# A change to a kernel

A Trainium2 kernel in raw Bass. Each change is traced through the code before it is run; then its result is given, and at the end why.

## The inputs

From the reference program:

~~~python
D_MODEL = 1024
BATCH = 1
SEQ = 512
DEPTH = 2
GRID_W = 64
CTX_LEN = 256
EPS = 1e-6
F_MIN = 1e-6
A_HEAD_DIM = 128
A_HEADS = D_MODEL // (2 * A_HEAD_DIM)
A_WIDTH = A_HEADS * A_HEAD_DIM
HGRN_CHUNK = 64
B_GROUPS = 4
B_WIDTH = D_MODEL - A_WIDTH
B_GROUP_DIM = B_WIDTH // B_GROUPS
B_CHUNK = 128
EV_IN = 5 * A_WIDTH + 2 * B_WIDTH
C_WIDTH = D_MODEL // 4
C_GROUPS = 4
C_GROUP_DIM = C_WIDTH // C_GROUPS
MLA_V_DIM = 128
MLA_HEADS = (D_MODEL - C_WIDTH) // MLA_V_DIM
MLA_NOPE = 128
MLA_ROPE = 64
MLA_QK = MLA_NOPE + MLA_ROPE
Q_LORA = 384
KV_LORA = 256
OD_IN = C_WIDTH + Q_LORA + KV_LORA + MLA_ROPE
ROPE_THETA = 10000.0
ATTN_BLOCK = 128
D_FF = 2816
CONV_W = 3
HEAD_DIM = 64
MIX_WIDTH = D_MODEL
A_HEADS_2 = MIX_WIDTH // 2 // HEAD_DIM
A_PATTERNS = ((128, 1), (512, 4), (2048, 16))
B_HEADS = MIX_WIDTH // 2 // (2 * HEAD_DIM)
C_HEADS = MIX_WIDTH // HEAD_DIM
C_KV_HEADS = C_HEADS // 4
C_HALF_WINDOW = 128
Q_BLOCK = 128
A_WIDTH_2 = A_HEADS_2 * HEAD_DIM
def setup_inputs(seed=0):
    out = dict(first_inputs(seed))
    for name, value in second_inputs(seed + 1).items():
        if name != "x":
            out[name + "_2"] = value
    return out
def setup_inputs(seed=0):
    import zlib
    import numpy as np
    out = dict(_drawn_inputs(seed))
    spreads = {}
    factors = {'ctx': 6.542,
     'norm_mix_w': 7.765,
     'norm_ffn_w': 6.514,
     'ev_onorm_w': 8.0,
     'ev_vnorm_w': 8.0,
     'ev_bs': 3.59,
     'od_qa_norm_w': 8.0,
     'od_w_qb': 2.852,
     'od_kva_norm_w': 8.0,
     'od_q_norm_w': 8.0,
     'od_k_norm_w': 8.0,
     'ffn_conv_b': 8.0,
     'ada_b_2': 4.487,
     'norm_g_2': 5.438,
     'diff_lq1_2': 8.0,
     'diff_lk1_2': 8.0,
     'diff_lq2_2': 8.0,
     'diff_lk2_2': 8.0,
     'diff_subln_g_2': 8.0,
     'c_sink_2': 5.434}
    for name, (base, spread) in spreads.items():
        noise = np.random.default_rng([zlib.crc32(name.encode()), seed]).standard_normal(out[name].shape)
        drawn = base * np.exp(spread * noise) if base else spread * noise
        out[name] = jnp.asarray(drawn.astype(out[name].dtype))
    for name, factor in factors.items():
        out[name] = (out[name] * factor).astype(out[name].dtype)
    return out
~~~

## The kernel

This version passes the check below. Parts that the changes do not touch are left out, as marked.

~~~python
from contextlib import ExitStack
import itertools
import numpy as np
import concourse.bass as bass
from concourse import mybir
F32 = mybir.dt.float32
F32R = mybir.dt.float32r
U32 = mybir.dt.uint32
ALU = mybir.AluOpType
ACT = mybir.ActivationFunctionType
AX = mybir.AxisListType
P = 128
D = 1024
KT = D // P
S = 512
CTX = 256
T = S + CTX
# ... lines 18 to 22 left out
HEADS_M = 6
# ... lines 24 to 29 left out
LQ, LK, LD = NL, NL + 1, NL + 2
# ... lines 31 to 43 left out
    at, out = 0, {}
# ... lines 45 to 56 left out
LATER = dict(up0=(0, 20), up1=(20, 8))
LATER_PER, LATER_FIRST = 4, 16
SPLIT = dict(
    win0=(10, D), win1=(10, D), wmlp=(8, D), wout0=(8, D), up0=(2 * FT, D), down0=(FT, D), winM=(8, D), qb=(9, 3 * P), kvb=(6, 4 * P), woutM=(8, D),
    up1=(2 * FT, D), down1=(FT, D), winE=(32, D), woutE=(8, D), winC=(20, D), woutC=(8, D),
)
SPLIT_BEFORE, _n = {}, 0
for _name, (_k, _) in SPLIT.items():
# ... lines 65 to 72 left out
LAST_SUM = dict(
    win0=lambda k: 2 * k + 1 if k < 6 else 14 + 2 * (k - 7), win1=lambda k: 2 * k + 1 if k < 6 else 14 + 2 * (k - 7),
    wmlp=lambda k: (1, 3, 6, 6, 9, 9, 11, 13)[k], wout0=lambda k: 2 * k + 1, winM=lambda k: k if k < 5 else 2 * k - 4, qb=lambda k: k, kvb=lambda k: 7 * (k // 2) + (6 if k % 2 else 3),
    woutM=lambda k: k, winE=lambda k: k, woutE=lambda k: 2 * (k - 3) + 1 if k < 6 else k, winC=lambda k: k, woutC=lambda k: k,
)
SUMS = dict(
# ... lines 79 to 84 left out
    mS=(24, (0, 2)), mT=(24, (4,)), mV=(6, (6,)), mL=(6, (7,)), woutM=(8, B8),
    n3=(2, (6, 7)), n3d=(2, (4, 5)), up1=(44, (0, 1, 2, 3)), down1=(8, B8),
    n4=(2, (2, 3)), n4d=(2, (4, 5)), winE=(32, B8), aS=(32, (0, 1, 2, 3)), aT=(32, (4, 5)), aV=(4, (6,)), aL=(4, (7,)),
    bS=(32, (0, 1, 2, 3)), bT=(16, (4, 5)), bV=(4, (6,)), bL=(4, (7,)), nB=(5, (6, 7)), woutE=(8, B8),
    n5=(2, (6, 7)), n5d=(2, (4, 5)), winC=(20, B8), cS=(64, (0, 1, 2, 3)), cT=(64, (4, 5)), cV=(8, (6,)), cL=(8, (7,)), woutC=(8, B8),
# ... lines 90 to 100 left out
def bank_use(stage, k, loops=0):
# ... lines 102 to 118 left out
U_HALF = S // 2 + 2
# ... lines 120 to 126 left out
        self.eng, self.sem, self.n = eng, sem, 0
# ... lines 128 to 143 left out
def two_blocks(nc, dram, out):
    with ExitStack() as ctx:
        def sb(name, *shape):
            return ctx.enter_context(nc.sbuf_tensor(name, [P, *shape], F32))
        def sem(name):
            return ctx.enter_context(nc.semaphore(name))
# ... lines 150 to 168 left out
        RING, HB = NSLOT * SLOT, KT * T
        def parts(name, at, *shape):
            with nc.sbuf_tensor(f"{name}_before", [P, at], F32), nc.sbuf_tensor(name, [P, *shape], F32R) as place:
                assert at + int(np.prod(shape)) <= RING + HB + ARENA
            return place[:]
        H_AT, ARENA_AT = RING, RING + HB
        WHR, WLR = parts("w_high", 2 * D, 2, D), parts("w_low", 4 * D, 2, D)
        HH = (parts("h_high", H_AT, KT, S), parts("h_ctx_high", H_AT + KT * S, KT, CTX))
        LOW_AT = dict(n1=24 * T, n2=15 * T, n3=24 * T, n4=32 * S + 64, n5=32 * S + 64)
        LOW = {at: (parts(f"h_low{at}", ARENA_AT + at, KT, S), parts(f"h_ctx_low{at}", ARENA_AT + at + KT * S, KT, CTX))
# ... lines 179 to 181 left out
        UNS = {x: [parts(f"unscaled{x}{j}", ARENA_AT + at, KT, 2, U_HALF) for j, at in enumerate(ats)] for x, ats in U_AT.items()}
        WK_AT = 18 * T
        YP = parts("y_first", H_AT, 2, KT // 2, T)
        YQ = parts("y_last", ARENA_AT + WK_AT + 7 * S, 2, KT // 2, T)
        YH, YLo = (parts(f"y{x}", ARENA_AT + x * KT * S, KT, S) for x in (0, 1))
        IN_W0 = parts("in_parts_w0", ARENA_AT + WK_AT, 7, S)
        IN_R = parts("in_parts_r", ARENA_AT + WK_AT + 7 * S, 14, S)
        IN_Q = parts("in_parts_q", ARENA_AT + WK_AT + 22 * S + 12, 2, S)
        IN_ROW = parts("in_parts_row", ARENA_AT + ARENA - 3 * ADA_COLS - 4, 3, CTX)
        IN_Y = parts("in_parts_y", ARENA_AT + 2 * T, 3, S)
# ... lines 192 to 200 stand in the diff
        QLH, QLL = (parts(f"q_lat{x}", ARENA_AT + at, 3, S) for x, at in enumerate((14 * S + 3 * T, 24320)))
        KVH, KVL = (parts(f"kv_lat{x}", H_AT + 6 * S + x * 2 * T, 2, T) for x in (0, 1))
        ring = sb("ring", NSLOT, SLOT)
        Hbuf = sb("Hbuf", HB)
        arena = sb("arena", ARENA)
        HL = Hbuf[:, 0:KT * S].rearrange("p (k n) -> p k n", k=KT)
# ... lines 207 to 272 left out
        def open_bank(eng, stage, k, loops=0):
# ... lines 274 to 279 left out
        def await_sums(eng, stage, k, loops=0):
# ... lines 281 to 285 left out
        def await_taken(eng, stage, k, loops=0):
            b, used = bank_use(stage, k, loops)
            eng.wait_ge(bank_free[b], used + 1)
        def await_all_taken(eng, stage, n=None):
# ... lines 290 to 292 left out
        def split_use(stage, k, pairs=0):
            n = SPLIT_BEFORE[stage] + k
            return n % 2, pairs + n // 2
        def load_split(eng, stage, k, row, pairs=0):
            p, used = split_use(stage, k, pairs)
            if not (isinstance(used, int) and used == 0):
                eng.wait_ge(raw_spent[p], used)
            L = SPLIT[stage][1]
            eng.dma_start(RAW[p][:, 0:L], dram[stage][row]).then_inc(raw_full[p], 16)
        def before(stage, k):
# ... lines 303 to 305 left out
            at = names.index(stage)
# ... lines 307 to 312 left out
        def v_chunk(stage, k):
            unended = 0
            for x, runs in V_RUNS.items():
                for run in runs:
                    first, n = run[0:2]
                    if x == stage and first <= k < first + n:
                        return run, k - first, k == first + n - 1, unended + k - first
                    unended += n - 1
            return None
        def await_spent(eng, stage, k, pairs=None):
# ... lines 323 to 333 left out
            elif stage == "woutE" and k < 3:
# ... lines 335 to 339 left out
        def split_hi(stage, k, pairs=0, spent=None):
# ... lines 341 to 347 left out
            nc.scalar.activation(WH[p][:, 0:L], RAW[p][:, 0:L], ACT.Copy).then_inc(w_hi, 1)
        def split_lo(stage, k, pairs=0):
            p, _ = split_use(stage, k, pairs)
            L = SPLIT[stage][1]
            nc.gpsimd.wait_ge(w_hi, 2 * pairs + (SPLIT_BEFORE[stage] + k + 1))
            for at in range(0, L, L // 2):
                to = slice(at, at + L // 2)
                ins = nc.gpsimd.tensor_tensor(WL[p][:, to], RAW[p][:, to], WH[p][:, to].bitcast(F32), ALU.subtract)
            ins.then_inc(raw_spent[p], 1)
        def await_parts(eng, stage, k, pairs=0):
# ... lines 358 to 363 left out
        def squared(stage):
# ... lines 365 to 367 left out
            return [(k, j) for k, it in enumerate(items) for j in range(len(it[0]))]
        def square_no(stage, k, j):
            n = sum(len(squared(x)) for x in NORM_STAGES[:NORM_STAGES.index(stage)])
            return n + squared(stage).index((k, j))
        def square_use(stage, k, j):
            return places().index((stage, k, j))
# ... lines 374 to 385 left out
        def pair_no(stage, k, j):
            return KT // 2 * PAIRED.index((stage, k)) + j // 2
# ... lines 388 to 394 left out
        def batch_of(stage, k):
            return [k in x for x in batches(stage)].index(True)
        def batch_no(stage, b):
            return sum(len(batches(x)) for x in NORM_STAGES[:NORM_STAGES.index(stage)]) + b
# ... lines 399 to 438 left out
        def mean(pe, stage, k, some=None):
# ... lines 440 to 500 left out
        def scale_tile(stage, k, j, tick=None):
            srcs, _, gains, dsts = ITEMS[stage][k][0:4]
# ... lines 503 to 520 left out
        def shift_even(stage, k):
            _, _, _, dsts, shifts, _, _ = ITEMS[stage][k]
# ... lines 523 to 525 left out
        def shift_high(stage, k, between=None):
            _, _, _, dsts, shifts, highs, _ = ITEMS[stage][k]
# ... lines 528 to 535 left out
        def even_low(stage, k, j):
            _, _, _, dsts, shifts, highs, lows = ITEMS[stage][k]
# ... lines 538 to 540 left out
        def odd_low(stage, k, j):
            _, _, _, dsts, _, highs, lows = ITEMS[stage][k]
            nc.gpsimd.wait_ge(h_hi, KT * (PARTED[stage] + k) + j + 1)
            nc.gpsimd.tensor_tensor(lows[j], dsts[j], highs[j].bitcast(F32), ALU.subtract).then_inc(h_odd, 1)
# ... lines 545 to 565 left out
        def u_high(norm, tiles_):
            srcs, _, gains = ITEMS[norm][0][0:3]
            for k in tiles_:
                if k == 0:
                    nc.scalar.activation(UNS[norm][0][:, :, 0, S // 2:U_HALF], u_shifts(norm), ACT.Copy).then_inc(u_hi, 1)
                nc.scalar.activation(UNS[norm][0][:, k, :, 0:S // 2], halves(srcs[k]), ACT.Identity, scale=gains[k])\
                    .then_inc(u_hi, 1)
        def u_low(norm, tiles_):
            srcs, _, gains = ITEMS[norm][0][0:3]
            for k in tiles_:
                if k == 0:
                    nc.vector.wait_ge(u_hi, u_base(norm) + 1)
                    nc.vector.tensor_tensor(UNS[norm][1][:, :, 0, S // 2:U_HALF], u_shifts(norm),
                                            UNS[norm][0][:, :, 0, S // 2:U_HALF].bitcast(F32), ALU.subtract).then_inc(u_lo, 1)
# ... lines 580 to 585 left out
        def unscaled_sums(pe, norm, x, between):
# ... lines 587 to 589 left out
            for k in range(KT):
# ... lines 591 to 593 left out
                for j, (w, u) in enumerate(((wh, uh), (wh, ul), (wl, uh))):
                    begin, end = k == 0 and j == 0, k == KT - 1 and j == 2
                    second = nc.tensor.matmul(banks[0][:, 0:S // 2], w[:, cols], u[:, k, 1, 0:S // 2], start=begin, stop=end)
                    first = nc.tensor.matmul(banks[1][:, 0:U_HALF], w[:, cols], u[:, k, 0, :], start=begin, stop=end)
# ... lines 598 to 612 left out
        def times_row(step, norm, x, to):
            stage = DEFERRED[norm]
            a, b = await_sums(nc.vector, stage, x), await_sums(nc.vector, norm + "d", x)
            nc.vector.wait_ge(u_row, list(DEFERRED).index(norm) + 1)
# ... lines 617 to 646 left out
        def split_features(pe, stage, c, sums, g, kt, width, src, segs, ready=None, loops=0, pairs=0):
            wh, wl = await_parts(pe, stage, c, pairs)
            for i, s in enumerate(segs):
                bank = open_bank(pe, sums, g + i, loops)
                n = SEGS[s][1]
                for k in range(kt):
# ... lines 653 to 655 left out
                    cols = slice(k * width, k * width + P)
# ... lines 657 to 661 left out
        def split_tokens(pe, stage, c, sums, g, kt, width, m0, src, groups):
            wh, wl = await_parts(pe, stage, c)
            for group in groups:
                bank = open_bank(pe, sums, g)
                for j, t in enumerate(group):
                    for k in range(kt):
                        hi, lo = src(t, k)
                        cols = slice(k * width + m0, k * width + m0 + P)
# ... lines 670 to 676 left out
        def split_values(pe, stage, c, src):
            wh, wl = await_parts(pe, stage, c)
            (_, _, per, width, first_sum, tiles_), place, last, _ = v_chunk(stage, c)
            share = 512 // width
            for t in range(tiles_):
# ... lines 682 to 685 left out
                for k in range(per):
                    hi, lo = src(t, per * place + k)
                    cols = slice(k * width, (k + 1) * width)
# ... lines 689 to 704 left out
        def in_part(x, s, k, low_):
            i = 2 * k + low_
# ... lines 707 to 718 left out
            i, a = k // 2 * 2 + low_, k % 2 * CTX
            place = IN_Q[:, i - 6, :] if i > 5 else IN_R[:, (10, 7, 8, 11, 12, 13)[i], :]
            return place[:, a:a + CTX]
        def y_part(k, low_):
            return (YQ if k >= KT // 2 else YP)[:, low_, k % (KT // 2), :]
        def in_parts(x):
            return lambda s, k: (in_part(x, s, k, 0), in_part(x, s, k, 1))
        def in_tok_parts(x):
            def at(t, k):
                s, a = (0, t * P) if t < 4 else (1, (t - 4) * P)
                return tuple(in_part(x, s, k, low_)[:, a:a + P] for low_ in range(2))
# ... lines 730 to 732 left out
        def part_high(x, s, some=range(KT)):
            for k in some:
                nc.scalar.activation(in_part(x, s, k, 0), H[s][:, k, :], ACT.Copy).then_inc(part_hi, 1)
        def part_low(x):
            for s in range(2):
                for k in range(KT):
                    nc.gpsimd.wait_ge(part_hi, 2 * KT * (x - 1) + KT * s + k + 1)
                    nc.gpsimd.tensor_tensor(in_part(x, s, k, 1), H[s][:, k, :], in_part(x, s, k, 0).bitcast(F32),
                                            ALU.subtract).then_inc(part_lo, 1)
# ... lines 742 to 744 left out
        at = CONST_AT["masks"][0]
# ... lines 746 to 779 left out
        STEPS = hgrn_steps()
        def step_mods(r, n):
            return FIRST_MODS + ROUND_MODS * r + n
        def score_sum(n, x):
            return SCORE_SUMS * n + SCORE_ORDER.index(x)
# ... lines 785 to 823 left out
        def qk_items():
            heads = [(M_QN[:, h, :], C("ones"), P, V("qn", 0)) for h in range(6)]
            heads += [(M_QP[:, j, :], C("ones64"), 64, V("qp", 0)) for j in range(3)]
# ... lines 827 to 835 left out
        def hidden_parts(l, x, c):
# ... lines 837 to 839 left out
            return [GS[:, p, low_, :, 0:n] for low_ in range(2)]
# ... lines 841 to 848 left out
        (M_C, M_QL, M_KV, M_PE, M_QN, M_QP, M_KN, M_V, M_P, M_T, M_COS, M_SIN) = carve(
# ... lines 850 to 856 left out
        qk_hi, qk_lo = sem("qk_hi"), sem("qk_lo")
        def key_sum(h, s):
            return 7 * (h // 2) + 2 * (h % 2) + s
        M_PARTED = [("r", 0), ("k", 0), ("q", 0), ("t", 0), ("k", 1), ("q", 1), ("t", 1), ("k", 2), ("q", 2), ("k", 3), ("q", 3),
                    ("t", 2), ("k", 4), ("q", 4), ("k", 5), ("q", 5)]
        def m_parts(what, x):
            if what == "r":
                return M_PE[:, 0, :], M_RH, M_RL
            if what == "k":
# ... lines 866 to 873 stand in the diff
        m_exp = sem("m_exp")
        m_val = sem("m_val")
        m_inv = sem("m_inv")
        (E_QA, E_KA, E_VA, E_QB, E_KB, E_VB, E_G, E_SP, E_T, E_BIAS) = carve(
            (4, S), (4, S), (4, 4, P), (4, S), (4, S), (4, 4, P), (8, S), (6, S), (2, 2, 4, P), (2, 2 * 896))
        (C_Q, C_K, C_V, C_G) = carve((8, S), (2, S), (4, 2, P), (8, S))
        BIAS_N = dict(a=896, b=896, c=384)
# ... lines 881 to 909 left out
        ITEMS = dict(
# ... lines 911 to 927 left out
        def roots(stage):
            for b, batch in enumerate(batches(stage)):
# ... lines 930 to 935 left out
        def scales(stage):
            for b, batch in enumerate(batches(stage)):
# ... lines 938 to 942 left out
        def _(sp):
# ... lines 944 to 955 left out
            for k in range(4):
                load_split(sp, "win0", k, k)
# ... lines 958 to 960 left out
            for k in range(4, 10):
                load_split(sp, "win0", k, k)
            for k in range(2):
                load_split(sp, "win1", k, k)
            await_sums(sp, "win0", 18)
            load_mods(range(2, 2 * ROUND_MODS))
            for k in range(2, 4):
                load_split(sp, "win1", k, k)
            load_mods(range(2 * ROUND_MODS + 2, 2 * ROUND_MODS + 4))
            for k in range(4, 10):
                load_split(sp, "win1", k, k)
            for k in range(2):
                load_split(sp, "wmlp", k, k)
# ... lines 974 to 976 left out
            for k in range(2, 4):
                load_split(sp, "wmlp", k, k)
# ... lines 979 to 981 left out
            for k in range(4, 8):
                load_split(sp, "wmlp", k, k)
            def late_vector(to, x):
                sp.dma_start(to, dram["late_c"][x]).then_inc(late_c, 16)
            def late_pair(stage, q):
                first, _ = LATER[stage]
                m = LATER_PER * first + 2 * q
# ... lines 989 to 992 left out
            def load_up(stage):
                n, pairs, lag = SPLIT[stage][0], 2 * LATER[stage][1], 3 if stage == "up0" else 7
                for k in range(lag + 1):
                    load_split(sp, stage, k, k)
                    if k == 3 and stage == "up0":
# ... lines 998 to 1000 left out
                        for x, to in enumerate((LATE_C, LATE_CC, LATE_C2)):
                            late_vector(to, x)
                    elif k == 3:
                        await_sums(sp, "mL", HEADS_M - 1)
                        late_vector(LATE_C, 2)
                late_pair(stage, 0)
                first = (lag + 1) // 2
                if stage == "up0":
                    last = (lag + pairs) // 2
                    with sp.Fori(first, last) as i:
                        for k in range(2):
                            load_split(sp, stage, k, i * 2 + k, i)
                            late_pair(stage, i * 2 + (k - lag))
                    load_split(sp, stage, 0, 2 * last, last)
                    late_pair(stage, pairs - 1)
                    load_split(sp, stage, 1, 2 * last + 1, last)
                    last += 1
                else:
                    last = first + pairs - 1
                    with sp.Fori(first, last) as i:
                        for k in range(2):
                            load_split(sp, stage, k, i * 2 + k, i)
                        late_pair(stage, i + (1 - first))
                if last < n // 2:
                    with sp.Fori(last, n // 2) as i:
                        for k in range(2):
                            load_split(sp, stage, k, i * 2 + k, i)
# ... lines 1028 to 1032 left out
                        p2 = pp - 2 - PAIRS_BEFORE[k2]
                        await_taken(sp, k2 + "S", 8 * p2 + 7)
                    sp.dma_start(E_BIAS[:, pp % 2, 0:BIAS_PAIR[kind]], dram["bias_" + kind][p])\
                        .then_inc(e_bias[pp % 2], 16)
            for stage, (n, _) in SPLIT.items():
                if stage in ("win0", "win1", "wmlp"):
                    continue
# ... lines 1040 to 1046 stand in the diff
                            load_split(sp, stage, k, i * 2 + k, i)
                    await_sums(sp, "winE", 1)
                    tables("a", range(2))
                    first = 8
                with sp.Fori(first // 2, n // 2) as i:
                    for k in range(2):
                        load_split(sp, stage, k, i * 2 + k, i)
                if n % 2:
                    load_split(sp, stage, n - 1, n - 1)
# ... lines 1056 to 1062 left out
                if stage == "winE":
                    for k in range(2):
                        load_split(sp, "woutE", k, k)
# ... lines 1066 to 1068 left out
                if stage == "winC":
                    for k in range(2):
                        load_split(sp, "woutC", k, k)
# ... lines 1072 to 1077 left out
        def _(pe):
# ... lines 1079 to 1130 left out
            def hgrn(r):
# ... lines 1132 to 1136 left out
                def scores(n):
# ... lines 1138 to 1151 left out
                    for l, m in enumerate(LEVELS[:NL - 1]):
                        for at in range(0, P, 2 * m):
                            k0, q0 = (at + m, at) if back else (at, at + m)
                            rows = slice(k0, k0 + m) if m >= 32 else slice(at, at + 2 * m)
                            for h in range(2):
                                for c in range(2):
                                    ins = nc.tensor.matmul(bank[rows, h, c, q0:q0 + m], WK[:, w, l, h, c, rows],
# ... lines 1159 to 1167 left out
                def updates(n):
                    _, chunks, i = STEPS[n]
# ... lines 1170 to 1172 left out
                    for j, ch in enumerate(chunks[:5 - 2 * i]):
# ... lines 1174 to 1177 left out
                def outputs(n):
# ... lines 1179 to 1183 left out
                    for j, ch in enumerate(chunks):
# ... lines 1185 to 1212 left out
            for q in range(4):
                for i, (a, n) in enumerate(SEGS):
# ... lines 1215 to 1225 left out
            def ffn(l, segs, norm, after):
# ... lines 1227 to 1241 left out
                for x in range(2):
                    def hidden(c, pairs, start, stop):
# ... lines 1244 to 1247 left out
                        for s in segs:
                            a, n = SEGS[s]
                            per = S // n
                            for m in range(KT // 2):
# ... lines 1252 to 1255 left out
                                for j in range(2):
                                    hi, lo = (g[:, j, a:a + n] for g in hidden_parts(l, x, c))
                                    cols = slice(S * j + m * P, S * j + (m + 1) * P)
                                    MM = nc.tensor.matmul
                                    MM(to, wh[:, cols], hi, start=start and m % per == 0 and j == 0, stop=False,
                                       skip_group_check=True)
                                    MM(to, wh[:, cols], lo, start=False, stop=False, skip_group_check=True)
                                    ins = MM(to, wl[:, cols], hi, start=False, stop=stop and j == 1, skip_group_check=True)
# ... lines 1264 to 1275 left out
            def project_both():
                parted_ = lambda s, k: tuple(y_part(k, x)[:, SEGS[s][0]:sum(SEGS[s])] for x in range(2))
                for half in range(2):
                    for c in range(2):
                        wh, wl = await_parts(pe, "wout0", c)
                        for s, (a, n) in enumerate(SEGS):
                            bank = bank_ap("wout0", 2 * c + s) if half else open_bank(pe, "wout0", 2 * c + s)
                            for k in range(KT // 2 * half, KT // 2 * (half + 1)):
# ... lines 1284 to 1286 left out
                                cols = slice(k * P, (k + 1) * P)
                                MM, to = nc.tensor.matmul, bank[:, 0:n]
                                MM(to, wh[:, cols], hi, start=(k == 0), stop=False, skip_group_check=True)
                                MM(to, wh[:, cols], lo, start=False, stop=False, skip_group_check=True)
                                ins = MM(to, wl[:, cols], hi, start=False, stop=(k == KT - 1), skip_group_check=True)
# ... lines 1292 to 1329 left out
            for h in range(6):
                wh, wl = await_parts(pe, "kvb", h)
                MM = nc.tensor.matmul
                if h % 2 == 0:
                    for j in range(2):
                        for s, (_, n) in enumerate(SEGS):
                            bank = open_bank(pe, "kvb", key_sum(h + j, s))[:, 0:n]
                            for k in range(2):
                                hi, lo = seg_of(KVH, k, s), seg_of(KVL, k, s)
                                cols = slice((2 * k + j) * P, (2 * k + j + 1) * P)
                                MM(bank, wh[:, cols], hi, start=(k == 0), stop=False)
                                MM(bank, wh[:, cols], lo, start=False, stop=False)
                                ins = MM(bank, wl[:, cols], hi, start=False, stop=(k == 1))
                            sums_done(ins, "kvb", key_sum(h + j, s))
                else:
                    for t in range(6):
# ... lines 1346 to 1348 left out
                        for k in range(2):
                            hi, lo = (x[:, k, t * P:(t + 1) * P] for x in (KVH, KVL))
                            cols = slice(2 * k * P, 2 * (k + 1) * P)
                            MM(to, hi, wh[:, cols], start=(k == 0), stop=False)
                            MM(to, lo, wh[:, cols], start=False, stop=False)
                            ins = MM(to, hi, wl[:, cols], start=False, stop=(k == 1))
# ... lines 1355 to 1370 left out
            for j in range(3):
                bank = open_bank(pe, "ropeq", j)
                await_taken(pe, *spread_sum("nqk", 6 + j))
                sums_done(nc.tensor.matmul(bank[:, :], C("rot"), M_QP[:, j, :], start=True, stop=True), "ropeq", j)
# ... lines 1375 to 1382 left out
            await_all_taken(pe, "fb")
            await_all_taken(pe, "nqk")
            pe.wait_ge(m_rope, 4)
            for b in range(8):
                pe.wait_ge(bank_free[b], BANKS_BEFORE["mS"][b])
            units = [(h, i) for h in range(HEADS_M) for i in range(4)]
            def m_scores(u):
# ... lines 1390 to 1410 stand in the diff
                open_bank(pe, "mT", u)
                for t in range(6):
                    ins = nc.tensor.transpose(ps[:, 4 + t // 4, (t % 4) * P:(t % 4 + 1) * P],
                                              M_P[:, u % 3, t * P:(t + 1) * P], ident)
                sums_done(ins, "mT", u)
            def m_values(u):
# ... lines 1417 to 1442 left out
            project_out("woutM", YH, YLo, (0,), 8)
# ... lines 1444 to 1452 left out
            def attention(kind):
# ... lines 1454 to 1477 left out
                def values(u):
# ... lines 1479 to 1484 left out
                    for j, t in enumerate(kts):
                        for x in sets:
                            half = slice(0, P) if kind == "b" else slice(64 * x, 64 * x + 64)
# ... lines 1488 to 1494 left out
                def norms(p):
# ... lines 1496 to 1498 left out
                    for i in range(4):
                        for x in range(1 if kind == "b" else 2):
                            half = slice(0, P) if kind == "b" else slice(64 * x, 64 * x + 64)
# ... lines 1502 to 1515 left out
            def half_sums(c):
                x, first = divmod(c, 3)
                wh, wl = await_parts(pe, "woutE", c)
                for m in range(2):
                    bank = bank_ap("woutE", 2 * first + m) if x else open_bank(pe, "woutE", 2 * first + m)
                    for k in range(KT // 2):
# ... lines 1522 to 1525 left out
                        cols = slice((KT // 2 * m + k) * P, (KT // 2 * m + k + 1) * P)
                        hi, lo = (y[:, KT // 2 * x + k, :] for y in (YH, YLo))
                        begin, end = x == 0 and k == 0, x == 1 and k == KT // 2 - 1
                        MM = nc.tensor.matmul
                        MM(bank[:, :], wh[:, cols], hi, start=begin, stop=False, skip_group_check=True)
                        MM(bank[:, :], wh[:, cols], lo, start=False, stop=False, skip_group_check=True)
                        ins = MM(bank[:, :], wl[:, cols], hi, start=False, stop=end, skip_group_check=True)
                    if x:
                        sums_done(ins, "woutE", 2 * first + m)
# ... lines 1535 to 1546 left out
            for c in range(6, 8):
                split_features(pe, "woutE", c, "woutE", c, KT, P, lambda s, k: (YH[:, k, :], YLo[:, k, :]), (0,))
# ... lines 1549 to 1557 left out
            project_out("woutC", YH, YLo, (0,), 20)
            means(pe, "n6")
        @block.scalar
        def _(act):
# ... lines 1562 to 1569 left out
            def mod_row(g):
                act.wait_ge(ada_sums, g + 1)
                A(ADA_ROW[:, g % 3, :], ps[:, ADA_BANK, 0:ADA_COLS], ACT.Copy).then_inc(ada_row, 1)
# ... lines 1573 to 1587 left out
            def y_high(y, to, n):
                for k in range(KT):
                    A(to[:, k, :], y[:, k, 0:n], ACT.Copy).then_inc(y_hi, 1)
            def hgrn(r):
# ... lines 1592 to 1605 left out
                for j in range(2):
                    for i, (a, n) in enumerate(SEGS):
# ... lines 1608 to 1622 left out
                def exps(n, x):
                    d, chunks, _ = STEPS[n]
# ... lines 1625 to 1707 left out
            for k in range(KT // 2):
                A(y_part(k, 0), Y[:, k, :], ACT.Copy).then_inc(y_hi, 1)
# ... lines 1710 to 1721 left out
            def ffn(l, segs, after):
# ... lines 1723 to 1725 left out
                def gate_pair(c, i, ahead_=True):
# ... lines 1727 to 1731 left out
                    if c and isinstance(i, int) and i == FT // 2 - 1:
                        A(hidden_parts(l, 0, 0)[0], inner_pair(0, width), ACT.Copy).then_inc(g_hi, 1)
# ... lines 1734 to 1751 left out
                for x in range(2):
                    def g_high(c, i=0):
                        A(hidden_parts(l, x, c)[0], inner_pair(c, width, i), ACT.Copy).then_inc(g_hi, 1)
# ... lines 1755 to 1771 left out
            for k in range(KT // 2, KT):
                act.wait_ge(y_ready, k - KT // 2 + 1)
                A(y_part(k, 0), Y[:, k, :], ACT.Copy).then_inc(y_hi, 1)
# ... lines 1775 to 1815 left out
            for g, to in enumerate(dst):
                if first_sum.get(g, 0) >= 2:
                    ahead("winM", first_sum[g])
                if g >= 2:
                    bank = await_sums(act, "winM", g)
                    taken(A(to, bank[:, 0:to.shape[-1]], ACT.Copy), "winM", g)
# ... lines 1822 to 1834 left out
                if g == 8:
                    for k in range(3):
# ... lines 1837 to 1840 left out
                        A(QLH[:, k, :], M_QL[:, k, :], ACT.Copy).then_inc(lat_hi, 1)
# ... lines 1842 to 1844 left out
            for g in range(9):
                if g == 4:
                    for s in range(2):
                        await_taken(act, *spread_sum("nlat", 1 + s))
                    A(KVH, M_KV, ACT.Copy).then_inc(lat_hi, 1)
# ... lines 1850 to 1852 left out
                taken(A(M_QN[:, 2 * c + m, :] if m < 2 else M_QP[:, c, :], bank[:, :], ACT.Copy), "qb", g)
            split_hi("kvb", 0)
            split_hi("kvb", 1)
            for h in range(6):
# ... lines 1857 to 1859 left out
                for x in () if h % 2 else (h, h + 1):
                    for s in range(2):
                        bank = await_sums(act, "kvb", key_sum(x, s))
                        taken(A(seg_of(M_KN, x, s), bank[:, 0:SEGS[s][1]], ACT.Copy), "kvb", key_sum(x, s))
            root("nqk", 1)
            for t in range(4):
                bank = await_sums(act, "fa", t)
                taken(A(M_AB[:, t, :, :].rearrange("p c n -> p (c n)"), bank[:, :], ACT.Copy), "fa", t)
            split_hi("woutM", 0)
            split_hi("woutM", 1)
            def part_keys(first, last):
                for what, x in M_PARTED[first:last]:
                    if what == "r":
                        act.wait_ge(m_rope, 1)
                        await_taken(act, *spread_sum("nlat", 4))
                    elif what == "t":
                        act.wait_ge(m_rope, 2 + x)
                    else:
                        if x >= 2:
# ... lines 1879 to 1885 stand in the diff
                    part_keys(4, 7)
                if u in (4, 8, 12, 16):
                    part_keys(*((7, 9), (9, 12), (12, 14), (14, 16))[u // 4 - 1])
                if u < 24:
                    h, i = divmod(u, 4)
                    act.wait_ge(m_max, u + 1)
                    if u >= 3:
# ... lines 1893 to 1899 left out
                if u >= 2:
# ... lines 1901 to 1908 left out
                    taken(A(M_T[:, w % 3, :, :], ps[:, 4:6, :].rearrange("p b n -> p (b n)")[:, 0:T]
                            .rearrange("p (t n) -> p t n", t=6), ACT.Copy), "mT", w)
# ... lines 1911 to 1913 left out
            out_squares("woutM", "n3", "up1", 1)
# ... lines 1915 to 1920 left out
            for g in range(2, 32):
# ... lines 1922 to 1925 left out
                elif dst[g]:
                    bank = await_sums(act, "winE", g)
                    taken(A(dst[g][0], bank[:, :], ACT.Copy, scale=dst[g][1]), "winE", g)
            split_hi("woutE", 0)
            split_hi("woutE", 1)
            def attention(kind):
                n = 4 * PAIRS[kind]
                for u in range(n + 2):
# ... lines 1934 to 1947 left out
                    if kind == "b" and 6 <= u < 10:
                        if u == 6:
                            await_taken(act, "aL", 3)
                        A(YH[:, u - 6, :], HL[:, u - 6, :], ACT.Copy).then_inc(y_hi, 1)
                    if u >= 2:
# ... lines 1953 to 1957 left out
                        taken(A(to, bank[:, 0:to.shape[1] * P].rearrange("p (t n) -> p t n", n=P), ACT.Copy),
# ... lines 1959 to 1962 left out
            split_hi("woutE", 2)
            root("nB", 0)
            split_hi("woutE", 3)
            for k in range(KT // 2, KT):
                act.wait_ge(y_ready, k + 1)
                A(YH[:, k, :], HL[:, k, :], ACT.Copy).then_inc(y_hi, 1)
            for c in range(2, KT):
                split_hi("woutE", c + 2) if c + 2 < KT else split_hi("winC", c + 2 - KT)
                for k in {3: (0, 1), 4: (2, 3), 5: (4, 5), 6: (6,), 7: (7,)}.get(c, ()):
                    await_taken(act, "woutE", k)
# ... lines 1973 to 1976 left out
            for g in range(2, 20):
# ... lines 1978 to 1981 left out
                if g < 10:
                    to, scale = (C_Q[:, g, :], 0.125) if g < 8 else (C_K[:, g - 8, :], 1.0)
                    taken(A(to, bank[:, :], ACT.Copy, scale=scale), "winC", g)
                else:
                    taken(A(C_G[:, g - 12, :], bank[:, :], ACT.Silu), "winC", g)
            split_hi("woutC", 0)
            split_hi("woutC", 1)
# ... lines 1989 to 1991 left out
            out_squares("woutC", "n6", None, 1)
        @block.gpsimd
        def _(pool):
            TT = nc.gpsimd.tensor_tensor
            def differences(r, n, between=None):
                d, chunks, _ = STEPS[n]
# ... lines 1998 to 2009 left out
                TT(wk(w, LQ).rearrange("p h (x e) -> p h x e", e=LEAF), by_leaf,
                   mids.to_broadcast([P, 2, CTX // LEAF, LEAF]), ALU.subtract).then_inc(hg_diff, 1)
                if between:
                    split_lo(*between)
                for l, m in enumerate(LEVELS):
# ... lines 2015 to 2018 left out
                    for second in (False, True):
                        part = slice(y, 2 * y) if second else slice(0, y)
                        x, mine = to[:, :, :, part], mid_of[:, :, :, part]
                        ins = TT(x, mine, at, ALU.subtract) if second == (d == 0) else TT(x, at, mine, ALU.subtract)
# ... lines 2023 to 2046 left out
            for stage, (n, _) in SPLIT.items():
                if stage in ("win0", "win1", "wmlp"):
                    continue
                first = 0
                if stage in parted:
                    first = 1
# ... lines 2053 to 2056 left out
                    if parted[stage] in DEFERRED:
                        first = 2
# ... lines 2059 to 2064 left out
                    if stage == "winM":
                        first = 3
# ... lines 2067 to 2070 left out
                if stage == "kvb":
# ... lines 2072 to 2076 left out
                            if k >= 9:
                                await_taken(pool, "kvb", key_sum(*divmod(k - 9, 2)))
                            pool_square("nqk", k, 0)
                        split_lo(stage, c)
                    for k in range(11, 21):
                        await_taken(pool, "kvb", key_sum(*divmod(k - 9, 2)))
                        pool_square("nqk", k, 0)
# ... lines 2084 to 2089 stand in the diff
                    for x in range(2):
                        for c in range(2):
                            split_lo(stage, RUN * x + c)
                        if x:
                            add_pairs("n2" if stage == "down0" else "n4", 0, range(1, KT // 2, 2))
                        with pool.Fori(0, RUN // 2 - 1) as i:
                            for c in range(2, 4):
                                split_lo(stage, RUN * x + c, i)
                        split_lo(stage, RUN * x + RUN - 1)
                    continue
                if stage == "woutE":
                    first = 1
                    for k in range(2):
                        split_lo(stage, k)
                    for k in range(KT // 2):
                        pool.wait_ge(y_hi, 16 + k + 1)
                        TT(YLo[:, k, :], HL[:, k, :], YH[:, k, :].bitcast(F32), ALU.subtract).then_inc(y_first, 1)
# ... lines 2107 to 2109 left out
                with pool.Fori(first, n // 2) as i:
# ... lines 2111 to 2115 left out
        def _(dve):
# ... lines 2117 to 2121 left out
            TT(small[:, 72:80], V("lb"), V("lb"), ALU.subtract).then_inc(lb_step, 1)
# ... lines 2123 to 2130 left out
            step.link(TT(small[:, 56:64], small[:, 72:80], small[:, 72:80], ALU.subtract))
            step.mark(TS(small[:, 64:72], small[:, 56:64], -1.0, 1.0, ALU.mult, ALU.add))
            step.link(TT(small[:, 5:6], small[:, 4:5], small[:, 3:4], ALU.subtract))
# ... lines 2134 to 2177 left out
            def hgrn(r):
# ... lines 2179 to 2206 left out
                def operands(n):
                    d, chunks, _ = STEPS[n]
# ... lines 2209 to 2214 left out
                    for l, m in enumerate(LEVELS):
                        for second in (False, True):
                            whole = WK[:, w, LQ if second == (d == 0) else LK, :, :, :]
                            ins = TT(leaves(WK[:, w, l, :, :, :], m, second), leaves(whole, m, second),
# ... lines 2219 to 2238 left out
                def states(n):
# ... lines 2240 to 2243 left out
                    for j, ch in enumerate(chunks[:5 - 2 * i]):
# ... lines 2245 to 2256 left out
                def results(n):
                    _, chunks, _ = STEPS[n]
# ... lines 2259 to 2266 left out
                def gates():
                    for j in range(2):
                        for i, (a, m) in enumerate(SEGS):
# ... lines 2270 to 2293 left out
            def both_low(k):
                dve.wait_ge(y_hi, k + 1)
                TT(y_part(k, 1), Y[:, k, :], y_part(k, 0).bitcast(F32), ALU.subtract).then_inc(y_lo, 1)
# ... lines 2297 to 2338 left out
            def ffn(l, segs, after):
# ... lines 2340 to 2346 left out
                def first_low():
                    hi, lo = hidden_parts(l, 0, 0)
                    dve.wait_ge(g_hi, G_BEFORE[l] + 1)
                    TT(lo, inner_pair(0, width), hi.bitcast(F32), ALU.subtract).then_inc(g_lo, 1)
# ... lines 2351 to 2425 left out
                for x in range(2):
                    def g_low(c, i=0, x=x):
                        hi, lo = hidden_parts(l, x, c)
                        dve.wait_ge(g_hi, i * 2 + (G_BEFORE[l] + RUN * x + c + 1))
                        TT(lo, inner_pair(c, width, i), hi.bitcast(F32), ALU.subtract).then_inc(g_lo, 1)
# ... lines 2431 to 2456 left out
            def y_low(y, hi, lo, n, before):
                for k in range(KT):
                    dve.wait_ge(y_hi, before + k + 1)
                    TT(lo[:, k, :], y[:, k, 0:n], hi[:, k, :].bitcast(F32), ALU.subtract).then_inc(y_lo, 1)
# ... lines 2461 to 2491 left out
            TT(KVL, M_KV, KVH.bitcast(F32), ALU.subtract).then_inc(lat_lo, 1)
# ... lines 2493 to 2623 left out
            def low_part(k):
                dve.wait_ge(y_hi, 16 + k + 1)
                TT(YLo[:, k, :], HL[:, k, :], YH[:, k, :].bitcast(F32), ALU.subtract).then_inc(y_lo, 1)
# ... lines 2627 to 2710 left out
def laid_out(a):
# ... lines 2712 to 2724 left out
    first, second = a["ada_w"][1].T.reshape(48, P, D), np.concatenate([w.T.reshape(24, P, D) for w in a["ada_w_2"]])
# ... lines 2726 to 2744 left out
        for first, n, per, width, _, _ in runs:
# ... lines 2746 to 2788 left out
~~~

## The check

Each version is built for the chip and then run in the instruction-level simulator with its race detector on. The run must end, and the outputs must be finite and agree with the reference within bounds. A version can fail by a data race, a semaphore race, a deadlock, NaN or inf, wrong values, a read of memory that it has not written, or a refusal by the build. The simulator fills memory that was never written with NaN and refuses most reads of bytes that still belong to an earlier tile.

## Change 1, to the kernel above

~~~diff
--- before.py
+++ after.py
@@ -192,9 +192,10 @@
         M_KH = [parts(f"key_high{x}", at, T) for x, at in enumerate((ARENA_AT + 3072, ARENA_AT))]
         M_KL = [parts(f"key_low{x}", at, T) for x, at in enumerate((H_AT + 3072, ARENA_AT + T))]
         M_RH, M_RL = (parts(f"key_rot{x}", ARENA_AT + 24320 + x * T, T) for x in range(2))
-        M_TH, M_TL = ([parts(f"query_rot{x}{j}", at, S) for j, at in enumerate(ats)] for x, ats in enumerate((
-            (H_AT + KT * S, H_AT + KT * S + 2 * S, ARENA_AT + 24320 + 2 * T),
-            (H_AT + KT * S + S, H_AT + KT * S + 3 * S, ARENA_AT + 24320 - 2 * S))))
+        M_TS = [parts(f"query_rot{h}", at, S) for h, at in enumerate((
+            H_AT + KT * S, H_AT + KT * S + S, H_AT + KT * S + 2 * S, H_AT + KT * S + 3 * S,
+            ARENA_AT + 24320 + 2 * T, ARENA_AT + 24320 - 2 * S))]
+        M_TLOW = [parts(f"query_rot_low{x}", ARENA_AT + 11 * S + 3 * T + x * S, S) for x in range(3)]
         GS = parts("hidden", H_AT, 2, 2, 2, T)
         G1 = [(parts("hidden_first0", ARENA_AT + 32 * T, 2, T), SQR.rearrange("p k n -> p (k n)")[:, 0:2 * T].rearrange("p (k n) -> p k n", k=2)),
               [parts(f"hidden_first1{x}", ARENA_AT + 22 * S + x * 2 * S, 2, S) for x in range(2)]]
@@ -866,8 +867,9 @@
                 return M_KN[:, x, :], M_KH[x % 2], M_KL[x % 2]
             if what == "q":
                 return M_QN[:, x, :], SQR[:, 2 * (x % 2), :], SQR[:, 2 * (x % 2) + 1, :]
-            return M_QP[:, x, :], M_TH[x], M_TL[x]
+            return M_QP[:, x, :], M_TS[2 * x:2 * x + 2], M_TLOW[x]
         m_tab = sem("m_tab")
+        rot_in = [sem(f"rot_in{h}") for h in range(HEADS_M)]
         m_dft = sem("m_dft")
         m_rope = sem("m_rope")
         m_max = sem("m_max")
@@ -1040,7 +1042,14 @@
                 if stage in LATER:
                     load_up(stage)
                     continue
-                first = 2 if stage in ("woutE", "woutC") else 0
+                first = 2 if stage in ("woutE", "woutC", "woutM") else 0
+                if stage == "woutM":
+                    for k in range(2):
+                        load_split(sp, stage, k, k)
+                    for h in range(HEADS_M):
+                        sp.wait_ge(qk_lo, M_PARTED.index(("t", h // 2)) + 1)
+                        mine, other = slice(64 * (h % 2), 64 * (h % 2) + 64), slice(64 - 64 * (h % 2), 128 - 64 * (h % 2))
+                        sp.dma_start(M_TS[h][other, :].bitcast(F32), M_TLOW[h // 2][mine, :].bitcast(F32)).then_inc(rot_in[h], 16)
                 if stage == "winE":
                     with sp.Fori(0, 4) as i:
                         for k in range(2):
@@ -1390,21 +1399,19 @@
                 h, i = units[u]
                 b = bank_use("mS", u)[0]
                 open_bank(pe, "mS", u)
-                o = 64 * (h % 2)
                 pe.wait_ge(qk_lo, max(M_PARTED.index(x) for x in (("q", h), ("t", h // 2))) + 1)
+                pe.wait_ge(rot_in[h], 16)
                 _, kh, kl = m_parts("k", h)
                 _, qh, ql = (x[:, i * P:(i + 1) * P] for x in m_parts("q", h))
-                _, th, tl = (x[o:o + 64, i * P:(i + 1) * P] for x in m_parts("t", h // 2))
-                rh, rl = M_RH[o:o + 64, :], M_RL[o:o + 64, :]
+                both = M_TS[h][:, i * P:(i + 1) * P]
                 MM = nc.tensor.matmul
                 for j, (a, n) in enumerate(SEGS):
                     to = ps[:, b + j, 0:n]
                     MM(to, qh, kh[:, a:a + n], start=True, stop=False)
                     MM(to, ql, kh[:, a:a + n], start=False, stop=False)
                     MM(to, qh, kl[:, a:a + n], start=False, stop=False)
-                    MM(to, th, rh[:, a:a + n], start=False, stop=False)
-                    MM(to, tl, rh[:, a:a + n], start=False, stop=False)
-                    ins = MM(to, th, rl[:, a:a + n], start=False, stop=True)
+                    MM(to, both, M_RH[:, a:a + n], start=False, stop=False)
+                    ins = MM(to, both, M_RL[:, a:a + n], start=False, stop=True)
                 sums_done(ins, "mS", u)
             def m_turn(u):
                 pe.wait_ge(m_exp, u + 1)
@@ -1879,7 +1886,11 @@
                             await_sums(act, "mS", 4 * x - 5)
                         await_taken(act, *spread_sum("nqk", 10 + 2 * x if what == "k" else x))
                     whole, high, _ = m_parts(what, x)
-                    A(high, whole, ACT.Copy).then_inc(qk_hi, 1)
+                    if what == "t":
+                        A(high[0], whole, ACT.Copy)
+                        A(high[1][64:128, :], whole[64:128, :], ACT.Copy).then_inc(qk_hi, 1)
+                    else:
+                        A(high, whole, ACT.Copy).then_inc(qk_hi, 1)
             part_keys(0, 4)
             for u in range(26):
                 if u == 1:
@@ -2084,6 +2095,7 @@
                     for x in range(len(M_PARTED)):
                         whole, high, low_ = m_parts(*M_PARTED[x])
                         pool.wait_ge(qk_hi, x + 1)
+                        high = high[0] if M_PARTED[x][0] == "t" else high
                         TT(low_, whole, high.bitcast(F32), ALU.subtract).then_inc(qk_lo, 1)
                     continue
                 if stage[:4] == "down":
~~~

### Trace

1. The hunks, in order.
 - Buffers: `M_TH`/`M_TL` become six per-head tiles `M_TS[h]` of [128, S] and three `M_TLOW[x]` at `ARENA_AT + 11*S + 3*T + x*S`.
 - `m_parts("t", x)` returns a list of two high tiles and one low tile; `rot_in[0..5]` are new semaphores.
 - SP: `woutM` loads 0 and 1 come out of the loop, then six 64-partition copies run from `M_TLOW` to `M_TS`, each adding 16 to `rot_in[h]`.
 - PE: three K=64 rotary matmuls per segment become two K=128 ones, with a wait on `rot_in[h]`.
 - ACT: for "t", two copies with one `qk_hi` increment.
 - Pool: the low part is taken from `high[0]`.

2. Places of `M_TS`. S=512, T=768, KT*S=4096, HB=6144. Heads 0..3 sit at H 4096, 4608, 5120, 5632, and the last ends at 6144, which is HB exactly. Heads 4 and 5 sit at arena 25856..26368 and 23296..23808. These are the six ranges that the old TH/TL used, so no bound moves.
 By x: t0 used H 4096 and 4608 before and still does; t1 uses 5120 and 5632; t2 uses the two arena ranges. Only the writer of the second range of each pair changes, from Pool to ACT and SP.

3. Does ACT write the second range too early? H 3072..6144 held KVH (3072..4608) and KVL (4608..6144). The kvb matmuls read both in the same groups: `MM(to, lo, wh...)` is followed by `MM(to, hi, wl...)`. The old ACT write of `M_TH[0]` at 4096 already fell on KVH, and that of `M_TH[1]` at 5120 on KVL. ACT's waits, m_rope and the `fa` sums among them, stand before both ranges alike. Matmuls complete in program order, so the wait that covered 5120 covers 4608 and 5632.
 For t2, the range at 23296 is written after `act.wait_ge(m_rope, 2 + x)` with x=2, that is 4, the count PE also treats as the end of all rotations. The carve sizes are left out. If they follow the model's widths (C 2S, QL 3S, KV 2T, PE T, QN 6S, QP 3S, KN 6T, V 6T, P 3T, T 3T), 23296 is `M_COS`, whose last use is the last rotation.

4. `M_TLOW` lies at arena 7936..9472. By the same widths, QP starts at 2S+3S+2T+T+6S = 11S+3T = 7936 and runs 3S to 9472, where QLH begins (`14 * S + 3 * T`), so the layout agrees with the printed addresses. `M_TLOW[x]` is then `M_QP[:, x, :]` itself. Is an in-place low part safe? Pool's `TT(low_, whole, high.bitcast(F32), ALU.subtract)` reads and writes the same element of each partition at the same address, which suits an elementwise stream. Both ACT copies that read `whole` precede it: Pool waits `qk_hi >= x+1`, which the second copy raises, and the ACT queue is strict FIFO. The ropeq matmul and the rotation read M_QP before `m_rope` reaches 2+x. That closes it.

5. Is the single increment for two ACT copies enough? The engine-attached increment fires on completion of the second; the first was issued ahead of it on a strict FIFO engine. The copies do not depend on each other. Count: one `qk_hi` per `M_PARTED` item, as before, 16 in all.

6. SP copies. h=0: waits qk_lo >= index(t,0)+1 = 4; mine 0:64, other 64:128; the low rows 0:64 go to `M_TS[0][64:128]`. ACT had written all 128 rows of `M_TS[0]`, and Pool reads all of them for the subtraction. The copy waits for that subtraction, so both the overwrite after a read and the overwrite after a write are ordered. h=1: mine 64:128, other 0:64; destination `M_TS[1][0:64]`, which ACT never writes; rows 64:128 came from `high[1][64:128, :]`. h=2,3 wait for 7; h=4,5 wait for 12. Each tile then holds high and low of one head, with every row written.
 Dtype: both sides are bitcast to F32, so nothing casts and HWDGE may carry it. The bits of `M_TLOW` were produced by Pool with an F32R output, so they are rounded already. Whether a builder check objects to an F32R operand filled through an F32 copy is not shown by any line.

7. PE: `pe.wait_ge(rot_in[h], 16)`, one DMA per semaphore, so 16 means landed and nothing else can meet the wait. It also keeps the qk_lo wait. The stationary operand `both` is [128,128] and the moving operands `M_RH[:, a:a+n]` are n=512 and 256, both from partition 0. Are both halves of M_RH equal? The old code read `M_RH[o:o+64]` with o=0 for even heads and 64 for odd ones, so each half holds the rotary key. Then both·RH = th·rh + tl·rh, and both·RL = th·rl + tl·rl. For odd heads the order of halves is swapped, which does not change the sum. The extra tl·rl is tiny and belongs to the exact product. Start and stop flags: start on the first matmul, stop on the fifth, one bank per segment.

8. Does SP stall something? SP now blocks until qk_lo = 12, which needs `part_keys(9, 12)` at u=8 on ACT. What must SP have supplied before? ACT's `split_hi("woutM", 0)` and `(1)` stand before `part_keys(0, 4)`; loads 0 and 1 are issued ahead of the waits. Load 2 and later serve weight slots that the first woutM matmuls must free, after attention. Units 0..7 use heads 0 and 1, released at qk_lo=4. Item t1 is produced at u=1 and needed at u=8; t2 is produced at u=8 and needed at u=16. No cycle shows. The loop starts at first//2 = 1 and runs to 4, so rows 2..7 follow rows 0, 1 with the same slots and `used` counts.

9. Later reuse: YLo covers arena 4096..8192, so tile 7 (7680..8192) crosses `M_TLOW[0]` at 7936. It also crosses `M_QN[5]` at 7424..7936, alive until the last query part at u=16. By then PE has passed `rot_in` for heads 0 and 1, so the copies out of `M_TLOW[0]` have landed. The other low tiles lie beyond YLo.

10. Weighing: no fault was found in printed lines. The riskiest access is the SP overwrite of half of `M_TS[h]`, closed by `sp.wait_ge(qk_lo, M_PARTED.index(("t", h // 2)) + 1)` before and `pe.wait_ge(rot_in[h], 16)` after. What remains open is the unseen carve and the builder's view of the bitcast copy. The version should pass.

Verdict before the run: it passes the check (chance of passing: 83 in 100).

### Result

The version passed the check. It also gave the right result on a Trainium2 chip.

## Why change 1 passed

A near version failed with a data race:

~~~text
RaceCondition: Serialization hazard (Pool instruction with Q7 core 4 reading SBUF partitions 64-79 then Pool instruction with Q7 core 0 reading SBUF partitions 64-79): the earlier instruction is Pool instruction #450 and engine Pool is only synchronized with Pool instructions through #447 when the current instruction issues; two Q7 cores both reading, or both writing, the same 16 SBUF partitions at the same time can corrupt data and hang the Pool engine (seen on trn2 hardware). Make the Pool engine wait for the earlier instruction's completion before it issues the current one.
Earlier instruction:
[cut]
~~~

From that version to this one:

~~~diff
--- before.py
+++ after.py
@@ -1888,5 +1888,5 @@
                     whole, high, _ = m_parts(what, x)
                     if what == "t":
-                        A(high[0][0:64, :], whole[0:64, :], ACT.Copy)
+                        A(high[0], whole, ACT.Copy)
                         A(high[1][64:128, :], whole[64:128, :], ACT.Copy).then_inc(qk_hi, 1)
                     else:
@@ -2096,10 +2096,6 @@
                         whole, high, low_ = m_parts(*M_PARTED[x])
                         pool.wait_ge(qk_hi, x + 1)
-                        if M_PARTED[x][0] == "t":
-                            for half_, rows in enumerate((slice(0, 64), slice(64, 128))):
-                                ins = TT(low_[rows, :], whole[rows, :], high[half_][rows, :].bitcast(F32), ALU.subtract)
-                            ins.then_inc(qk_lo, 1)
-                        else:
-                            TT(low_, whole, high.bitcast(F32), ALU.subtract).then_inc(qk_lo, 1)
+                        high = high[0] if M_PARTED[x][0] == "t" else high
+                        TT(low_, whole, high.bitcast(F32), ALU.subtract).then_inc(qk_lo, 1)
                     continue
                 if stage[:4] == "down":
~~~

The easiest place to break was the low part of a rotary item on Pool. Each item ends up in two tiles, `high[0]` and `high[1]`, split at partition 64, which invites one subtraction per half. The near version did that with `rows` of 0:64 and 64:128.

Its message names core 4 of an earlier Pool instruction and core 0 of a later one, both reading partitions 64-79. With cores counted from the start partition, only the 64:128 subtraction puts core 0 there. The 0:64 one uses cores 0 to 3, so the earlier instruction, #450, is likely the full-width subtraction of `("q", 0)`, the item before `("t", 0)`. Pool was synchronized with itself only through #447, and `pool.wait_ge(qk_hi, x + 1)` waits for ACT, not Pool. The rule comes from the message; the Trainium skill's GPSIMD page adds that consecutive Pool instructions are no barrier between cores.

Here `TT(low_, whole, high.bitcast(F32), ALU.subtract)` starts at partition 0 for every item, so each core keeps its own 16 partitions. That needs all 128 rows of `high[0]`, which `A(high[0], whole, ACT.Copy)` writes. Its rows 64:128 match `high[1]`'s until SP replaces them, and SP first waits on `qk_lo`. The version passed the check and on the chip; the near version on a chip is not run.

The trace in hindsight. Steps 4 to 6 carried the pass, but none asked which Pool core serves which partitions, the risk the near version shows.
Step 2: "Only the writer of the second range of each pair changes" is false; SP now also writes `M_TS[0][64:128]`, in a first range.
Step 3: "the wait that covered 5120 covers 4608" holds only of a wait ahead of item 3, such as the `fa` sums: 5120 is item 6, 4608 item 3. The wait for 4096 serves, since KVH is read last.
Step 8: "heads 0 and 1, released at qk_lo=4" is false; head 1 needs ("q", 1), so 6. "slots that the first woutM matmuls must free" is false; `load_split` waits `raw_spent`, raised by Pool's `split_lo`.
Steps 3, 4 and 9 rested on a guessed carve, step 7 on inferred equal halves of `M_RH`. The result settles the builder's acceptance of the bitcast copy.

To carry over. When a change splits an elementwise Pool instruction by partition rows, check whether a piece with a new start partition shares partitions with an earlier Pool instruction under another core number, with no wait on that instruction's completion.
